# A change to a kernel

A Trainium2 kernel in Tile. Each change is traced through the code before it is run; then its result is given, and at the end why.

## The inputs

From the reference program:

~~~python
D_MODEL = 1024
BATCH = 1
SEQ = 512
DEPTH = 1
N_META = 16
D_MIX = 2 * D_MODEL
EPS = 1e-6
HG_WIDTH = D_MIX // 2
HG_DK = 128
HG_HEADS = HG_WIDTH // 128
HG_DV = HG_WIDTH // HG_HEADS
HG_KEY = HG_HEADS * HG_DK
HG_CHUNK = 16
M2_WIDTH = D_MIX - HG_WIDTH
M2_HEADDIM = 64
M2_HEADS = M2_WIDTH // M2_HEADDIM
M2_STATE = 128
M2_GROUPS = 2
M2_HPG = M2_HEADS // M2_GROUPS
M2_GN = M2_GROUPS * M2_STATE
M2_XBC = M2_WIDTH + 2 * M2_GN
M2_CONV = 4
M2_CHUNK = 64
DT_MIN = 1e-3
DT_MAX = 1e-1
D_FF = 2816
FFN_CONV = 3
PROJ_SIZES = (HG_KEY, HG_KEY, HG_WIDTH, HG_WIDTH, M2_WIDTH, M2_XBC, M2_HEADS)
D_PROJ = sum(PROJ_SIZES)
PROJ_SPLITS = tuple(int(v) for v in np.cumsum(PROJ_SIZES)[:-1])
kernel_name = 'hybrid_hgrn2_mamba2_convffn'
_drawn_inputs = setup_inputs
def setup_inputs(seed: int = 0) -> dict:
    key = jax.random.key(seed)
    ks = jax.random.split(key, 20)
    f32 = jnp.float32
    def nrm(k, shape, scale):
        return scale * jax.random.normal(k, shape, f32)
    def gain(k, shape):
        return 1.0 + 0.05 * jax.random.normal(k, shape, f32)
    dt0 = jnp.exp(jax.random.uniform(ks[8], (DEPTH, M2_HEADS), f32,
                                     minval=math.log(DT_MIN), maxval=math.log(DT_MAX)))
    dt_bias = dt0 + jnp.log(-jnp.expm1(-dt0))
    a_log = jnp.log(jax.random.uniform(ks[9], (DEPTH, M2_HEADS), f32, minval=1.0, maxval=16.0))
    return {
        'x': nrm(ks[0], (BATCH, SEQ, D_MODEL), 1.0),
        'meta_tokens': nrm(ks[1], (N_META, D_MODEL), 1.0),
        'norm1_w': gain(ks[2], (DEPTH, D_MODEL)),
        'w_in': nrm(ks[3], (DEPTH, D_MODEL, D_PROJ), D_MODEL ** -0.5),
        'hg_lb_logits': nrm(ks[4], (DEPTH + 1, HG_KEY), 0.1),
        'hg_norm_w': gain(ks[5], (DEPTH, HG_WIDTH)),
        'm2_conv_w': nrm(ks[6], (DEPTH, M2_CONV, M2_XBC), M2_CONV ** -0.5),
        'm2_conv_b': nrm(ks[7], (DEPTH, M2_XBC), 0.02),
        'm2_dt_bias': dt_bias,
        'm2_a_log': a_log,
        'm2_d': gain(ks[10], (DEPTH, M2_HEADS)),
        'm2_norm_w': gain(ks[11], (DEPTH, M2_WIDTH)),
        'w_out': nrm(ks[12], (DEPTH, D_MIX, D_MODEL), D_MIX ** -0.5),
        'norm2_w': gain(ks[13], (DEPTH, D_MODEL)),
        'ffn_w_up': nrm(ks[14], (DEPTH, D_MODEL, 2 * D_FF), D_MODEL ** -0.5),
        'ffn_conv_w': nrm(ks[15], (DEPTH, FFN_CONV, 2 * D_FF), FFN_CONV ** -0.5),
        'ffn_conv_b': nrm(ks[16], (DEPTH, 2 * D_FF), 0.02),
        'ffn_w_down': nrm(ks[17], (DEPTH, D_FF, D_MODEL), D_FF ** -0.5),
        'final_norm_w': gain(ks[18], (D_MODEL,)),
    }
def setup_inputs(seed=0):
    import zlib
    import numpy as np
    out = dict(_drawn_inputs(seed))
    spreads = {}
    factors = {'hg_lb_logits': 8.0,
     'hg_norm_w': 3.04,
     'm2_conv_b': 3.345,
     'm2_d': 2.7,
     'ffn_conv_b': 4.606}
    for name, (base, spread) in spreads.items():
        noise = np.random.default_rng([zlib.crc32(name.encode()), seed]).standard_normal(out[name].shape)
        drawn = base * np.exp(spread * noise) if base else spread * noise
        out[name] = jnp.asarray(drawn.astype(out[name].dtype))
    for name, factor in factors.items():
        out[name] = (out[name] * factor).astype(out[name].dtype)
    return out
~~~

## The kernel

This version passes the check below.

~~~python
from contextlib import ExitStack
import concourse.bass as bass
import concourse.tile as tile
from concourse import mybir
from concourse._compat import with_exitstack
F32 = mybir.dt.float32
F32R = mybir.dt.float32r
I32 = mybir.dt.int32
AF = mybir.ActivationFunctionType
ALU = mybir.AluOpType
PSUM = bass.MemoryType.PSUM
DRAM = bass.MemoryType.DRAM
P = 128
SEQ = 512
META = 16
NT = META + SEQ
T0 = META - 2
NB = 4
DM = 1024
KD = DM // P
FF = 2816
KF = FF // P
NH = 8
MH = 16
EPS = 1e-6
HALF = 272
O = 512 - HALF
C_N1 = 0
C_LA = C_N1 + KD
C_LB = C_LA + NH
C_HN = C_LB + NH
C_CW = C_HN + NH
C_CB = C_CW + 48
C_D = C_CB + 12
C_MN = C_D + 8
C_N2 = C_MN + 8
C_FW = C_N2 + KD
C_FB = C_FW + 132
C_FN = C_FB + 44
C_BI = C_FN + KD
C_AL = C_BI + MH
C_ALL = C_AL + MH
GBUFS = 67
@with_exitstack
def tile_block(ctx: ExitStack, tc: tile.TileContext, xT, w_in, w_dt, w_out, w_up, w_down,
               par, consts, consti, out, dbg=None):
    nc = tc.nc
    V, A, G, PE = nc.vector, nc.scalar, nc.gpsimd, nc.tensor
    cp = ctx.enter_context(tc.tile_pool(name="cp", bufs=1))
    wp = ctx.enter_context(tc.tile_pool(name="wp", bufs=3))
    gp = ctx.enter_context(tc.tile_pool(name="gp", bufs=GBUFS))
    sp = ctx.enter_context(tc.tile_pool(name="sp", bufs=2))
    pj = ctx.enter_context(tc.tile_pool(name="pj", bufs=2, space=PSUM))
    px = ctx.enter_context(tc.tile_pool(name="px", bufs=4, space=PSUM))
    dp = ctx.enter_context(tc.tile_pool(name="dp", bufs=1, space=DRAM))
    def slot(name, n=NT, dtype=F32, parts=P):
        return gp.tile([parts, n], dtype, tag="g", name=name)
    def bank(name):
        return px.tile([P, 512], F32, tag="px", name=name)
    def banks2(name):
        return pj.tile([P, 1024], F32, tag="pj", name=name)
    def dump(name, ap):
        if dbg is not None and name in dbg:
            nc.sync.dma_start(dbg[name], ap)
    def bc(ap, n):
        return ap.unsqueeze(len(ap.shape)).broadcast_to(list(ap.shape) + [n])
    def blk(b):
        return (0, META) if b == 0 else (META + (b - 1) * P, META + b * P)
    pt = cp.tile([P, C_ALL], F32, name="pt")
    cf = cp.tile([P, 3, P], F32, name="cf")
    maskA = cp.tile([P, P], I32, name="maskA")
    def col(c):
        return pt[:, c:c + 1]
    ident, ones, maskC = cf[:, 0, :], cf[:, 1, :], cf[:, 2, :]
    eps = cp.tile([P, 1], F32, name="eps")
    V.memset(eps, EPS)
    QT, FT, IT, GT, ZT, XT, BT, CT = 0, 8, 16, 24, 32, 40, 48, 50
    order = [BT, CT, XT, XT + 1, XT + 2, XT + 3, BT + 1, CT + 1, XT + 4, XT + 5, XT + 6, XT + 7]
    order += [ZT + j for j in range(8)]
    for h in range(NH):
        order += [FT + h, QT + h, IT + h]
    order += [GT + h for h in range(NH)]
    chunks = [(("in", j), w_in[j], KD) for j in order]
    oorder = [(0, 1), (1, 1), (0, 0), (1, 0)]
    for j in range(2, KD):
        oorder += [(j, 1), (j, 0)]
    chunks += [(("out", j, s), w_out[j][:, s * KD * P:(s + 1) * KD * P], KD) for j, s in oorder]
    for j in range(KF):
        chunks += [(("up", j), w_up[j], KD), (("up", KF + j), w_up[KF + j], KD)]
    for j in range(KD):
        chunks += [(("dn", j, k0), w_down[j][:, k0 * P:(k0 + kc) * P], kc) for k0, kc in ((0, 8), (8, 8), (16, 6))]
    wdone = {}
    wnext = [0]
    def ahead(n, split=1):
        while wnext[0] < min(n, len(chunks)):
            key, src, kc = chunks[wnext[0]]
            name = "_".join(map(str, key))
            with tc.high_priority(offset=100000):
                raw = wp.tile([P, KD * P], F32, tag="raw", name=f"raw_{name}")
                hi = wp.tile([P, KD * P], F32R, tag="whi", name=f"whi_{name}")
                lo = wp.tile([P, KD * P], F32R, tag="wlo", name=f"wlo_{name}")
                step = kc * P // split
                for c in range(0, kc * P, step):
                    d = slice(c, c + step)
                    nc.sync.dma_start(raw[:, d], src[:, d])
                    A.activation(hi[:, d], raw[:, d], AF.Copy)
                    G.tensor_tensor(lo[:, d], raw[:, d], hi[:, d].bitcast(F32), ALU.subtract)
            wdone[key] = (hi, lo)
            wnext[0] += 1
    used = [0]
    def weights(*key):
        used[0] += 1
        ahead(used[0] + 2)
        return wdone.pop(key)
    def product(groups, xh, xl, t0, nk, k0=0):
        for k in range(len(xh)):
            first, last = k0 + k == 0, k0 + k == nk - 1
            for ps, (hi, lo) in groups:
                wh, wl = hi[:, k * P:(k + 1) * P], lo[:, k * P:(k + 1) * P]
                for w, x, s, e in ((wh, xh[k], first, False), (wh, xl[k], False, False), (wl, xh[k], False, last)):
                    for a0, a1 in ((t0, HALF), (HALF, NT)):
                        PE.matmul(ps[:, O + a0:O + a1], w, x[:, a0:a1], start=s, stop=e)
    uh, ul, xt = [], [], []
    for k in range(KD):
        t = slot(f"x{k}")
        if k == 0:
            ahead(1, split=4)
            nc.scalar.dma_start(pt[:], par)
        nc.sync.dma_start(t[:], xT[:, k, :])
        if k == 1:
            ahead(2)
        xt.append(t)
    nc.scalar.dma_start(cf[:], consts)
    wdt = cp.tile([P, KD * 16], F32, name="wdt")
    nc.scalar.dma_start(wdt[:], w_dt)
    nc.scalar.dma_start(maskA[:], consti)
    acc = None
    for k in range(KD):
        hi, lo = slot(f"u{k}_hi", dtype=F32R), slot(f"u{k}_lo", dtype=F32R)
        A.activation(hi[:], xt[k][:], AF.Copy, scale=col(C_N1 + k))
        V.scalar_tensor_tensor(lo[:], xt[k][:], col(C_N1 + k), hi[:].bitcast(F32), ALU.mult, ALU.subtract)
        uh.append(hi)
        ul.append(lo)
        sq = slot(f"sq{k}")
        if k % 2:
            A.activation(sq[:], xt[k][:], AF.Square)
        else:
            G.tensor_tensor(sq[:], xt[k][:], xt[k][:], ALU.mult)
        if acc is None:
            acc = sq
        else:
            V.tensor_tensor(acc[:], acc[:], sq[:], ALU.add)
    first = [banks2("pj_b0"), banks2("pj_c0")]
    w0 = [weights("in", BT), weights("in", CT)]
    product(list(zip(first, w0)), uh, ul, 0, KD)
    rstd1 = slot("rstd1")
    for n, (a0, a1) in enumerate(((0, HALF), (HALF, NT))):
        p = bank(f"psn{n}")
        PE.matmul(p[:, 0:a1 - a0], ones, acc[:, a0:a1], start=True, stop=True)
        A.activation(rstd1[:, a0:a1], p[:, 0:a1 - a0], AF.Ln, bias=eps[:], scale=1.0 / DM)
    A.activation(rstd1[:], rstd1[:], AF.Exp, scale=-0.5)
    count = [2]
    def proj(j, t0=0, ps=None):
        if ps is None:
            assert order[count[0]] == j
            count[0] += 1
            w = weights("in", j)
            ps = banks2(f"pj{j}")
            product([(ps, w)], uh, ul, t0, KD)
        r = slot(f"pr{j}")
        with tc.high_priority(offset=100000):
            V.tensor_tensor(r[:, t0:], ps[:, O + t0:O + NT], rstd1[:, t0:], ALU.mult)
        return r
    wdp = cp.tile([P, KD, P], F32R, name="wdp")
    G.memset(wdp[:].bitcast(F32), 0.0)
    wd3 = wdt[:].rearrange("p (k m) -> p k m", k=KD)
    A.activation(wdp[:, :, 0:16], wd3, AF.Copy)
    V.tensor_tensor(wdp[:, :, 32:48], wd3, wdp[:, :, 0:16].bitcast(F32), ALU.subtract)
    dtx = slot("dtx", parts=MH)
    dtl = slot("dtl", parts=MH)
    for n, (a0, a1) in enumerate(((0, HALF), (HALF, NT))):
        p = bank(f"psd{n}")
        for k in range(KD):
            PE.matmul(p[:, 0:a1 - a0], wdp[:, k, :], uh[k][:, a0:a1], start=k == 0, stop=False)
            PE.matmul(p[:, 0:a1 - a0], wdp[:, k, :], ul[k][:, a0:a1], start=False, stop=k == KD - 1)
        A.activation(dtl[:, a0:a1], p[32:32 + MH, 0:a1 - a0], AF.Copy)
        V.tensor_tensor(dtx[:, a0:a1], p[0:MH, 0:a1 - a0], dtl[:, a0:a1], ALU.add)
    V.tensor_tensor(dtx[:], dtx[:], rstd1[0:MH, :], ALU.mult)
    pst = bank("pst")
    for b in range(NB + 1):
        a0, a1 = blk(b)
        PE.transpose(pst[0:a1 - a0, b * MH:(b + 1) * MH], dtx[:, a0:a1], ident[0:MH, 0:MH])
    dm = cp.tile([P, 4, NB + 1, MH], F32, name="dm")
    x_, e_, z_, p_ = dm[:, 0], dm[:, 1], dm[:, 2], dm[:, 3]
    dt = cp.tile([P, NB + 1, MH], F32, name="dt")
    da = cp.tile([P, NB + 1, MH], F32, name="da")
    acm = cp.tile([P, NB + 1, MH], F32, name="acm")
    V.memset(x_[:, 0, :], 0.0)
    V.tensor_tensor(x_[0:META, 0, :], pst[0:META, 0:MH], pt[0:META, C_BI:C_BI + MH], ALU.add)
    V.tensor_tensor(x_[:, 1:], pst[:, MH:].rearrange("p (b h) -> p b h", h=MH)[:, 0:NB],
                    pt[:, C_BI:C_BI + MH].unsqueeze(1).broadcast_to([P, NB, MH]), ALU.add)
    V.scalar_tensor_tensor(e_, x_, -1.0, x_, ALU.mult, ALU.min)
    A.activation(e_, e_, AF.Exp)
    V.tensor_scalar(z_, e_, 2.0, None, ALU.add)
    V.reciprocal(z_, z_)
    V.tensor_tensor(z_, z_, e_, ALU.mult)
    V.tensor_tensor(e_, z_, z_, ALU.mult)
    V.tensor_scalar(p_, e_, 2.0 / 17, None, ALU.mult)
    for n in (15, 13, 11, 9, 7, 5, 3):
        V.scalar_tensor_tensor(p_, p_, 2.0 / n, e_, ALU.add, ALU.mult)
    V.scalar_tensor_tensor(p_, p_, 2.0, z_, ALU.add, ALU.mult)
    V.scalar_tensor_tensor(dt[:], x_, 0.0, p_, ALU.max, ALU.add)
    na = cp.tile([P, MH], F32, name="na")
    A.activation(na[:], pt[:, C_AL:C_AL + MH], AF.Exp)
    V.scalar_tensor_tensor(da[:], dt[:], -1.0, na[:].unsqueeze(1).broadcast_to([P, NB + 1, MH]), ALU.mult, ALU.mult)
    psa = bank("psa")
    NA = (NB + 1) * MH
    PE.matmul(psa[:, 0:MH], maskC[0:META, :], da[0:META, 0, :], start=True, stop=True)
    PE.matmul(psa[:, MH:NA], maskC, da[:, 1:, :], start=True, stop=True)
    PE.matmul(psa[:, NA:NA + MH], ones[0:META, :], da[0:META, 0, :], start=True, stop=True)
    PE.matmul(psa[:, NA + MH:NA + NB * MH], ones, da[:, 1:NB, :], start=True, stop=True)
    V.tensor_copy(acm[:], psa[:, 0:NA].rearrange("p (b h) -> p b h", h=MH))
    dec = cp.tile([P, NB, MH], F32, name="dec")
    dtd = cp.tile([P, NB, MH], F32, name="dtd")
    pl3 = psa[:, NA:NA + NB * MH].rearrange("p (b h) -> p b h", h=MH)
    V.tensor_tensor(dtd[:], pl3, acm[:, 0:NB, :], ALU.subtract)
    V.tensor_scalar(dtd[:], dtd[:], 0.0, None, ALU.min)
    A.activation(dec[:], pl3, AF.Exp)
    A.activation(dtd[:], dtd[:], AF.Exp)
    V.tensor_tensor(dtd[:], dtd[:], dt[:, 0:NB, :], ALU.mult)
    psr, psr0 = bank("psr"), bank("psr0")
    PE.transpose(psr0[0:MH, 0:META], acm[0:META, 0, :], ident[0:META, 0:META])
    for b in range(NB):
        PE.transpose(psr[0:MH, b * P:(b + 1) * P], acm[:, b + 1, :], ident)
    acr = slot("acr", parts=MH)
    V.tensor_copy(acr[:, 0:META], psr0[0:MH, 0:META])
    V.tensor_copy(acr[:, META:], psr[0:MH, :])
    acum_d = dp.tile([MH, NT], F32, name="acum_d")
    nc.sync.dma_start(acum_d[:], acr[:])
    abs_ = {}
    def load_ab(g):
        for h in range(8 * g, 8 * g + 8):
            abs_[h] = slot(f"ab{h}")
            nc.gpsimd.dma_start(abs_[h][:], acum_d[h:h + 1, :].partition_broadcast(P))
    load_ab(0)
    lbm = cp.tile([P, 3 * NH], F32, name="lbm")
    la, lb2 = pt[:, C_LA:C_LA + NH], pt[:, C_LB:C_LB + NH]
    mx, ea, eb = lbm[:, 0:NH], lbm[:, NH:2 * NH], lbm[:, 2 * NH:3 * NH]
    V.tensor_tensor(mx, la, lb2, ALU.max)
    V.tensor_tensor(ea, la, mx, ALU.subtract)
    V.tensor_tensor(eb, lb2, mx, ALU.subtract)
    A.activation(lbm[:, NH:3 * NH], lbm[:, NH:3 * NH], AF.Exp)
    V.tensor_tensor(eb, eb, ea, ALU.add)
    V.reciprocal(eb, eb)
    lbt = cp.tile([P, 2 * NH], F32, name="lbt")
    V.tensor_tensor(lbt[:, 0:NH], ea, eb, ALU.mult)
    V.tensor_scalar(lbt[:, NH:2 * NH], lbt[:, 0:NH], -1.0, 1.0, ALU.mult, ALU.add)
    def conv4(j, ps=None):
        r = proj(XT + j, ps=ps)
        c = slot(f"cv{j}")
        A.activation(c[:], r[:], AF.Identity, bias=col(C_CB + j), scale=col(C_CW + 36 + j))
        for s in (1, 2, 3):
            V.scalar_tensor_tensor(c[:, s:], r[:, 0:NT - s], col(C_CW + (3 - s) * 12 + j), c[:, s:],
                                   ALU.mult, ALU.add)
        A.activation(c[:], c[:], AF.Silu)
        return c
    ys = [None] * 8
    bts, cts, cbms, xdts, sss = {}, {}, {}, {}, {}
    def mamba_inputs(g):
        bts[g] = conv4(8 + g, first[0] if g == 0 else None)
        cts[g] = conv4(10 + g, first[1] if g == 0 else None)
        for t in range(4):
            ys[4 * g + t] = conv4(4 * g + t)
    def mamba_states(g):
        bt, ct, xs = bts[g], cts[g], ys[4 * g:4 * g + 4]
        cbm = slot(f"cbm{g}")
        psc, psm = bank(f"psc{g}"), bank(f"psm{g}")
        G.memset(cbm[:, 0:META], 0.0)
        PE.matmul(psm[0:META, 0:META], bt[:, 0:META], ct[:, 0:META], start=True, stop=True)
        for b in range(1, NB + 1):
            a0, a1 = blk(b)
            PE.matmul(psc[:, a0 - META:a1 - META], bt[:, a0:a1], ct[:, a0:a1], start=True, stop=True)
        V.tensor_tensor(cbm[0:META, 0:META], psm[0:META, 0:META], maskC[0:META, 0:META], ALU.mult)
        V.tensor_tensor(cbm[:, META:].rearrange("p (b i) -> p b i", b=NB),
                        psc[:].rearrange("p (b i) -> p b i", b=NB),
                        maskC.unsqueeze(1).broadcast_to([P, NB, P]), ALU.mult)
        btk = slot(f"btk{g}", 512)
        psb = bank(f"psb{g}")
        for b in range(NB):
            a0, a1 = blk(b)
            PE.transpose(psb[0:a1 - a0, b * P:(b + 1) * P], bt[:, a0:a1], ident)
        A.activation(btk[0:META, 0:P], psb[0:META, 0:P], AF.Copy)
        A.activation(btk[:, P:], psb[:, P:], AF.Copy)
        hs_ = slice(8 * g, 8 * g + 8)
        def h8(ap):
            return ap.rearrange("p (h d) -> p h d", h=8)
        xdt, ss = [], []
        for b in range(NB + 1):
            a0, a1 = blk(b)
            n = a1 - a0
            psx = bank(f"psx{g}_{b}")
            for t in range(4):
                PE.transpose(psx[0:n, t * P:(t + 1) * P], xs[t][:, a0:a1], ident)
            d = slot(f"xdt{g}_{b}", 512)
            V.tensor_tensor(h8(d[0:n, :]), h8(psx[0:n, :]), bc(dt[0:n, b, hs_], 64), ALU.mult)
            xdt.append(d)
            if b == NB:
                break
            d = slot(f"xdc{g}_{b}", 512)
            V.tensor_tensor(h8(d[0:n, :]), h8(psx[0:n, :]), bc(dtd[0:n, b, hs_], 64), ALU.mult)
            psu = bank(f"psu{g}_{b}")
            PE.matmul(psu[:], btk[0:n, b * P:(b + 1) * P], d[0:n, :], start=True, stop=True)
            s = slot(f"ss{g}_{b}", 512)
            if b == 0:
                A.activation(s[:], psu[:], AF.Copy)
            else:
                G.tensor_tensor(h8(s[:]), h8(ss[-1][:]), bc(dec[:, b, hs_], 64), ALU.mult)
                V.tensor_tensor(s[:], s[:], psu[:], ALU.add)
            ss.append(s)
        cbms[g], xdts[g], sss[g] = cbm, xdt, ss
    def mamba_heads(g):
        ct, cbm, xdt, ss = cts[g], cbms[g], xdts[g], sss[g]
        psym = bank(f"psym{g}")
        for t in range(4):
            psy = bank(f"psy{g}_{t}")
            for e in range(2):
                hg = 2 * t + e
                h = 8 * g + hg
                ab = abs_[h]
                L = slot(f"L{h}")
                for b in range(NB + 1):
                    a0, a1 = blk(b)
                    a0 = max(a0, T0)
                    V.tensor_scalar(L[:, a0:a1], ab[:, a0:a1], acm[:, b, h:h + 1], 0.0,
                                    ALU.subtract, ALU.min)
                A.activation(L[:, T0:], L[:, T0:], AF.Exp)
                A.activation(ab[:, META:], ab[:, META:], AF.Exp)
                V.tensor_tensor(L[:, T0:], L[:, T0:], cbm[:, T0:], ALU.mult)
                G.tensor_tensor(ab[:, META:], ab[:, META:], ct[:, META:], ALU.mult)
                q0 = 64 * e
                hc = slice(64 * hg, 64 * hg + 64)
                PE.matmul(psym[q0:q0 + 64, 2 * t:2 * t + 2], xdt[0][0:META, hc], L[0:META, T0:META],
                          start=True, stop=True)
                for b in range(1, NB + 1):
                    a0, a1 = blk(b)
                    dst = psy[q0:q0 + 64, a0 - META:a1 - META]
                    PE.matmul(dst, xdt[b][:, hc], L[:, a0:a1], start=True, stop=False)
                    PE.matmul(dst, ss[b - 1][:, hc], ab[:, a0:a1], start=False, stop=True)
            y = ys[4 * g + t]
            dcol = col(C_D + 4 * g + t)
            V.scalar_tensor_tensor(y[:, T0:META], y[:, T0:META], dcol, psym[:, 2 * t:2 * t + 2],
                                   ALU.mult, ALU.add)
            V.scalar_tensor_tensor(y[:, META:], y[:, META:], dcol, psy[:], ALU.mult, ALU.add)
            dump(f"y{4 * g + t}", y[:])
    obh, obl = [], []
    def mamba_norm(g):
        acc = None
        for j in range(4 * g, 4 * g + 4):
            z = proj(ZT + j, T0)
            A.activation(z[:, T0:], z[:, T0:], AF.Silu)
            y = ys[j]
            G.tensor_tensor(y[:, T0:], y[:, T0:], z[:, T0:], ALU.mult)
            A.activation(z[:, T0:], y[:, T0:], AF.Square)
            if acc is None:
                acc = z
            else:
                G.tensor_tensor(acc[:, T0:], acc[:, T0:], z[:, T0:], ALU.add)
        p0, p1 = bank(f"pg{g}"), bank(f"pgm{g}")
        PE.matmul(p0[:], ones, acc[:, META:], start=True, stop=True)
        PE.matmul(p1[:, 0:2], ones, acc[:, T0:META], start=True, stop=True)
        r = slot(f"rg{g}")
        A.activation(r[:, T0:META], p1[:, 0:2], AF.Ln, bias=eps[:], scale=1.0 / 512)
        A.activation(r[:, META:], p0[:], AF.Ln, bias=eps[:], scale=1.0 / 512)
        A.activation(r[:, T0:], r[:, T0:], AF.Exp, scale=-0.5)
        for j in range(4 * g, 4 * g + 4):
            y = ys[j]
            V.scalar_tensor_tensor(y[:, T0:], y[:, T0:], col(C_MN + j), r[:, T0:], ALU.mult, ALU.mult)
            hi, lo = slot(f"ob{j}_hi", dtype=F32R), slot(f"ob{j}_lo", dtype=F32R)
            A.activation(hi[:, T0:], y[:, T0:], AF.Copy)
            G.tensor_tensor(lo[:, T0:], y[:, T0:], hi[:, T0:].bitcast(F32), ALU.subtract)
            dump(f"ob{j}", y[:])
            obh.append(hi)
            obl.append(lo)
    mamba_inputs(0)
    mamba_states(0)
    mamba_heads(0)
    load_ab(1)
    mamba_inputs(1)
    mamba_states(1)
    mamba_heads(1)
    mamba_norm(0)
    mamba_norm(1)
    bS = cp.tile([P, NT], F32, name="bS")
    G.memset(bS[:], 0.0)
    G.memset(bS[:].rearrange("p (c t) -> p c t", t=16)[:, :, 15:16], 1.0)
    bP = [cp.tile([P, NT], F32, name=f"bP{i}") for i in range(2)]
    sc_t = [cp.tile([P, 512], F32, name=f"sc{i}") for i in range(2)]
    scm_t = [cp.tile([META, 2], F32, name=f"scm{i}") for i in range(2)]
    dd_t = [cp.tile([P, 36], F32, name=f"dd{i}") for i in range(2)]
    rq_t = [cp.tile([P, 2, 33], F32, name=f"rq{i}") for i in range(2)]
    for i in range(2):
        for t in (bP[i], sc_t[i], scm_t[i], dd_t[i]):
            G.memset(t[:], 0.0)
        G.memset(rq_t[i][:], 1.0)
    gb = cp.tile([P, 6, 32], F32, name="gb")
    G.memset(gb[:], 0.0)
    for i, n in enumerate((8, 4, 2)):
        G.memset(gb[:, i, :].rearrange("p (a c) -> p a c", c=n)[:, :, 0:1], 1.0)
        G.memset(gb[:, 3 + i, :].rearrange("p (a c) -> p a c", c=n)[:, :, n - 1:n], 1.0)
    def ch(ap):
        return ap.rearrange("p (c t) -> p c t", t=16)
    def vw(ap, n, lo):
        return ap.rearrange("p (a t) -> p a t", t=n)[:, :, lo:lo + n // 2].rearrange("p a (c t) -> p a c t", t=16)
    os_ = []
    def hgrn_head(h):
        i = h % 2
        f = proj(FT + h)
        A.activation(f[:], f[:], AF.Sigmoid)
        V.tensor_scalar(f[:], f[:], lbt[:, NH + h:NH + h + 1], lbt[:, h:h + 1], ALU.mult, ALU.add)
        q = proj(QT + h, T0)
        A.activation(q[:, T0:], q[:, T0:], AF.Silu)
        v = proj(IT + h)
        k = slot(f"k{h}")
        V.tensor_scalar(k[:], f[:], -1.0, 1.0, ALU.mult, ALU.add)
        V.tensor_copy(ch(bP[i][:])[:, :, 0:1], ch(f[:])[:, :, 0:1])
        pp = slot(f"pp{h}")
        V.tensor_tensor_scan(pp[:], f[:], bP[i][:], 0.0, ALU.mult, ALU.max)
        sf = slot(f"sf{h}")
        G.memset(sf[:, NT - 1:NT], 1.0)
        V.tensor_tensor_scan(sf[:, 0:NT - 1][:, ::-1], f[:, 1:NT][:, ::-1], bS[:, 0:NT - 1][:, ::-1], 1.0,
                             ALU.mult, ALU.max)
        V.tensor_tensor(q[:, T0:], q[:, T0:], pp[:, T0:], ALU.mult)
        V.tensor_tensor(k[:], k[:], sf[:], ALU.mult)
        dd, rq = dd_t[i], rq_t[i]
        V.tensor_copy(dd[:, 1:34].unsqueeze(2), ch(pp[:])[:, :, 15:16])
        V.reciprocal(rq[:, 0, 1::2], dd[:, 2:34:2])
        V.reciprocal(rq[:, 1, 0::2], dd[:, 1:34:2])
        sd = sp.tile([P, 6, 32], F32, tag="sd", name=f"sd{h}")
        for n in range(3):
            V.tensor_tensor_scan(sd[:, n, :], dd[:, 1:33], gb[:, n, :], 0.0, ALU.mult, ALU.max)
            V.tensor_tensor_scan(sd[:, 3 + n, ::-1], dd[:, 3:35][:, ::-1], gb[:, 3 + n, ::-1], 0.0,
                                 ALU.mult, ALU.max)
        d128 = sp.tile([P, NB], F32, tag="d128", name=f"d128_{h}")
        V.tensor_tensor(d128[:], sd[:, 0, 7::8], dd[:, 9:34:8], ALU.mult)
        qA, kA = slot(f"qA{h}", 512), slot(f"kA{h}")
        q_ = q[:, META:]
        k_ = k[:, META:]
        V.tensor_tensor(ch(qA[:]), ch(q_), bc(rq[:, 0, 1:], 16), ALU.mult)
        G.tensor_tensor(ch(kA[:]), ch(k[:]), bc(rq[:, 1, :], 16), ALU.mult)
        q128, k128 = slot(f"qS{h}", 512), slot(f"kS{h}", 384)
        V.tensor_tensor(ch(q128[:]), ch(q_), bc(sd[:, 0, :], 16), ALU.mult)
        G.tensor_tensor(ch(k128[:]), ch(k_[:, 0:384]), bc(sd[:, 3, 0:24], 16), ALU.mult)
        qB, kB, qC, kC = (slot(f"{n}{h}", 256) for n in ("qB", "kB", "qC", "kC"))
        def part(i, n, lo):
            return bc(sd[:, i, :].rearrange("p (a c) -> p a c", c=n)[:, :, lo:lo + n // 2], 16)
        def packed(t, c):
            return t[:].rearrange("p (a c t) -> p a c t", c=c, t=16)
        V.tensor_tensor(packed(qB, 2), vw(q_, 64, 32), part(2, 4, 2), ALU.mult)
        V.tensor_tensor(packed(kB, 2), vw(k_, 64, 0), part(5, 4, 0), ALU.mult)
        V.tensor_tensor(packed(qC, 4), vw(q_, 128, 64), part(1, 8, 4), ALU.mult)
        V.tensor_tensor(packed(kC, 4), vw(k_, 128, 0), part(4, 8, 0), ALU.mult)
        pv, pk, pm = bank(f"pv{h}"), bank(f"pk{h}"), bank(f"pm{h}")
        PE.transpose(pm[0:META, 0:P], v[:, 0:META], ident)
        for b in range(1, NB + 1):
            a0, a1 = blk(b)
            PE.transpose(pv[:, (b - 1) * P:b * P], v[:, a0:a1], ident)
        PE.transpose(pm[0:META, P:2 * P], k[:, 0:META], ident)
        for b in range(1, NB):
            PE.transpose(pk[:, (b - 1) * P:b * P], k128[:, (b - 1) * P:b * P], ident)
        vk0 = sp.tile([META, 2 * P], F32, tag="vk0", name=f"vk0_{h}")
        vt, kt = slot(f"vt{h}", 512), slot(f"kt{h}", 384)
        A.activation(vk0[:], pm[0:META, 0:2 * P], AF.Copy)
        A.activation(vt[:], pv[:], AF.Copy)
        A.activation(kt[:], pk[:, 0:384], AF.Copy)
        pS = bank(f"pS{h}")
        S = slot(f"S{h}", 512)
        PE.matmul(pS[:, 0:P], vk0[:, P:2 * P], vk0[:, 0:P], start=True, stop=True)
        for b in range(1, NB):
            PE.matmul(pS[:, b * P:(b + 1) * P], kt[:, (b - 1) * P:b * P], vt[:, (b - 1) * P:b * P],
                      start=True, stop=True)
        A.activation(S[:, 0:P], pS[:, 0:P], AF.Copy)
        for b in range(1, NB):
            V.scalar_tensor_tensor(S[:, b * P:(b + 1) * P], S[:, (b - 1) * P:b * P], d128[:, b - 1:b],
                                   pS[:, b * P:(b + 1) * P], ALU.mult, ALU.add)
        sc, scm = sc_t[i], scm_t[i]
        pa, pb = bank(f"pa{h}"), bank(f"pb{h}")
        PE.matmul(pm[0:META, 256:258], kA[:, 0:META], q[:, T0:META], start=True, stop=True)
        for b in range(NB):
            c = b * P
            PE.matmul(pa[:, c:c + P], kA[:, META + c:META + c + P], qA[:, c:c + P], start=True, stop=True)
        for b in range(NB):
            c, d = b * P, slice(b * 64, (b + 1) * 64)
            PE.matmul(pb[0:64, c:c + 64], kC[:, d], qC[:, d], start=True, stop=True)
            PE.matmul(pb[64:128, c:c + 64], kB[:, d], qB[:, d], start=True, stop=True)
        V.copy_predicated(scm[:], maskA[0:META, T0:META], pm[0:META, 256:258])
        s3 = sc[:].rearrange("p (b r) -> p b r", b=NB)
        V.copy_predicated(s3, maskA[:].unsqueeze(1).broadcast_to([P, NB, P]), pa[:].rearrange("p (b r) -> p b r", b=NB))
        b3 = pb[:].rearrange("p (b r) -> p b r", b=NB)
        V.tensor_copy(s3[0:64, :, 64:128], b3[0:64, :, 0:64])
        V.tensor_copy(s3[0:32, :, 32:64], b3[64:96, :, 0:32])
        V.tensor_copy(s3[64:96, :, 96:128], b3[96:128, :, 32:64])
        po = bank(f"po{h}")
        PE.matmul(pm[:, 288:290], vk0[:, 0:P], scm[:], start=True, stop=True)
        for b in range(1, NB + 1):
            c = (b - 1) * P
            PE.matmul(po[:, c:c + P], vt[:, c:c + P], sc[:, c:c + P], start=True, stop=False)
            PE.matmul(po[:, c:c + P], S[:, c:c + P], q128[:, c:c + P], start=False, stop=True)
        o = slot(f"o{h}")
        A.activation(o[:, T0:META], pm[:, 288:290], AF.Copy)
        A.activation(o[:, META:], po[:], AF.Copy)
        dump(f"o{h}", o[:])
        os_.append(o)
    rs_d = dp.tile([NH, NT], F32, name="rs_d")
    def hgrn_norm(h0):
        p0, p1 = bank(f"ph{h0}"), bank(f"phm{h0}")
        for e in range(4):
            o = os_[h0 + e]
            sq = slot(f"osq{h0 + e}")
            A.activation(sq[:, T0:], o[:, T0:], AF.Square)
            PE.matmul(p0[32 * e:32 * e + 32, :], ones[:, 0:32], sq[:, META:], start=True, stop=True)
            PE.matmul(p1[32 * e:32 * e + 32, 0:2], ones[:, 0:32], sq[:, T0:META], start=True, stop=True)
        r = slot(f"rh{h0}")
        A.activation(r[:, T0:META], p1[:, 0:2], AF.Ln, bias=eps[:], scale=1.0 / P)
        A.activation(r[:, META:], p0[:], AF.Ln, bias=eps[:], scale=1.0 / P)
        A.activation(r[:, T0:], r[:, T0:], AF.Exp, scale=-0.5)
        for e in range(4):
            h = h0 + e
            o = os_[h]
            nc.gpsimd.dma_start(rs_d[h:h + 1, T0:], r[32 * e:32 * e + 1, T0:])
            rb = slot(f"rb{h}")
            nc.gpsimd.dma_start(rb[:, T0:], rs_d[h:h + 1, T0:].partition_broadcast(P))
            V.scalar_tensor_tensor(o[:, T0:], o[:, T0:], col(C_HN + h), rb[:, T0:], ALU.mult, ALU.mult)
    for h in range(NH):
        hgrn_head(h)
        if h % 4 == 3:
            hgrn_norm(h - 3)
    oah, oal = [], []
    for h in range(NH):
        o = os_[h]
        sg = proj(GT + h, T0)
        A.activation(sg[:, T0:], sg[:, T0:], AF.Silu)
        V.tensor_tensor(o[:, T0:], o[:, T0:], sg[:, T0:], ALU.mult)
        hi, lo = slot(f"oa{h}_hi", dtype=F32R), slot(f"oa{h}_lo", dtype=F32R)
        A.activation(hi[:, T0:], o[:, T0:], AF.Copy)
        V.tensor_tensor(lo[:, T0:], o[:, T0:], hi[:, T0:].bitcast(F32), ALU.subtract)
        dump(f"oa{h}", o[:])
        oah.append(hi)
        oal.append(lo)
    hs, u2h, u2l = [], [], []
    pos = {}
    acc = None
    for j, s in oorder:
        w = weights("out", j, s)
        if s:
            pos[j] = banks2(f"pout{j}")
            product([(pos[j], w)], obh, obl, T0, 2 * KD)
            continue
        product([(pos[j], w)], oah, oal, T0, 2 * KD, KD)
        xr = slot(f"xr{j}")
        nc.scalar.dma_start(xr[:, T0:], xT[:, j, T0:])
        V.tensor_tensor(xr[:, T0:], xr[:, T0:], pos[j][:, O + T0:O + NT], ALU.add)
        dump(f"h{j}", xr[:])
        hs.append(xr)
        hi, lo = slot(f"u2h{j}", dtype=F32R), slot(f"u2l{j}", dtype=F32R)
        A.activation(hi[:, T0:], xr[:, T0:], AF.Copy, scale=col(C_N2 + j))
        V.scalar_tensor_tensor(lo[:, T0:], xr[:, T0:], col(C_N2 + j), hi[:, T0:].bitcast(F32),
                               ALU.mult, ALU.subtract)
        u2h.append(hi)
        u2l.append(lo)
        sq = slot(f"hsq{j}")
        A.activation(sq[:, T0:], xr[:, T0:], AF.Square)
        if acc is None:
            acc = sq
        else:
            V.tensor_tensor(acc[:, T0:], acc[:, T0:], sq[:, T0:], ALU.add)
    rstd2 = slot("rstd2")
    def second_norm():
        for n, (a0, a1) in enumerate(((T0, HALF), (HALF, NT))):
            p = bank(f"psn2_{n}")
            PE.matmul(p[:, 0:a1 - a0], ones, acc[:, a0:a1], start=True, stop=True)
            A.activation(rstd2[:, a0:a1], p[:, 0:a1 - a0], AF.Ln, bias=eps[:], scale=1.0 / DM)
        A.activation(rstd2[:, T0:], rstd2[:, T0:], AF.Exp, scale=-0.5)
    def conv3(j):
        w = weights("up", j)
        ps = banks2(f"pup{j}")
        product([(ps, w)], u2h, u2l, T0, KD)
        if j == 0:
            second_norm()
        r = slot(f"fr{j}")
        V.tensor_tensor(r[:, T0:], ps[:, O + T0:O + NT], rstd2[:, T0:], ALU.mult)
        c = slot(f"fc{j}", 512)
        A.activation(c[:], r[:, META:], AF.Identity, bias=col(C_FB + j), scale=col(C_FW + 88 + j))
        for s in (1, 2):
            V.scalar_tensor_tensor(c[:], r[:, META - s:NT - s], col(C_FW + (2 - s) * 44 + j), c[:],
                                   ALU.mult, ALU.add)
        return c
    ah, al = [], []
    for j in range(KF):
        c = conv3(j)
        A.activation(c[:], c[:], AF.Silu)
        c2 = conv3(KF + j)
        V.tensor_tensor(c2[:], c2[:], c[:], ALU.mult)
        hi, lo = slot(f"ac{j}_hi", 512, F32R), slot(f"ac{j}_lo", 512, F32R)
        A.activation(hi[:], c2[:], AF.Copy)
        V.tensor_tensor(lo[:], c2[:], hi[:].bitcast(F32), ALU.subtract)
        ah.append(hi)
        al.append(lo)
    def down(ps, ws, d):
        for (hi, lo), k0, kc in ws:
            for k in range(kc):
                wh, wl = hi[:, k * P:(k + 1) * P], lo[:, k * P:(k + 1) * P]
                xh, xl = ah[k0 + k][:, d], al[k0 + k][:, d]
                PE.matmul(ps, wh, xh, start=k0 + k == 0, stop=False)
                PE.matmul(ps, wh, xl, start=False, stop=False)
                PE.matmul(ps, wl, xh, start=False, stop=k0 + k == KF - 1)
    acc = slot("facc", 512)
    for j in range(KD):
        ws = [(weights("dn", j, k0), k0, kc) for k0, kc in ((0, 8), (8, 8), (16, 6))]
        hh = hs[j]
        sq = slot(f"fsq{j}", 512) if j else acc
        for d in ([slice(0, 512)] if j < KD - 1 else [slice(0, 256), slice(256, 512)]):
            n = d.stop - d.start
            dh = slice(META + d.start, META + d.stop)
            ps = bank(f"pdn{j}_{d.start}")
            down(ps[:, 0:n], ws, d)
            V.tensor_tensor(hh[:, dh], hh[:, dh], ps[:, 0:n], ALU.add)
            A.activation(sq[:, d], hh[:, dh], AF.Square)
            if j:
                V.tensor_tensor(acc[:, d], acc[:, d], sq[:, d], ALU.add)
            if j < KD - 1:
                continue
            p = bank(f"psn3_{d.start}")
            PE.matmul(p[:, 0:n], ones, acc[:, d], start=True, stop=True)
            r = slot(f"rstd3_{d.start}", n)
            A.activation(r[:], p[:, 0:n], AF.Ln, bias=eps[:], scale=1.0 / DM)
            A.activation(r[:], r[:], AF.Exp, scale=-0.5)
            for k in range(KD):
                V.scalar_tensor_tensor(hs[k][:, dh], hs[k][:, dh], col(C_FN + k), r[:], ALU.mult, ALU.mult)
                (nc.sync if k % 2 else nc.scalar).dma_start(out[k * P:(k + 1) * P, d], hs[k][:, dh])
def layout(x, meta_tokens, norm1_w, w_in, hg_lb_logits, hg_norm_w, m2_conv_w, m2_conv_b, m2_dt_bias,
           m2_a_log, m2_d, m2_norm_w, w_out, norm2_w, ffn_w_up, ffn_conv_w, ffn_conv_b, ffn_w_down,
           final_norm_w):
    import numpy as np
    c = np.ascontiguousarray
    def tiles(w):
        K, M = w.shape
        return c(w.reshape(K // P, P, M // P, P).transpose(2, 1, 0, 3)).reshape(M // P, P, K)
    def cols(v):
        return v.reshape(-1, P).T
    wi = w_in[0]
    h = np.concatenate([meta_tokens, x[0]], axis=0)
    main = 6656
    par = [cols(norm1_w[0]), cols(hg_lb_logits[0]), cols(hg_lb_logits[1]), cols(hg_norm_w[0])]
    par += [cols(m2_conv_w[0, k]) for k in range(4)] + [cols(m2_conv_b[0])]
    par += [cols(np.repeat(m2_d[0], 64)), cols(m2_norm_w[0]), cols(norm2_w[0])]
    par += [cols(ffn_conv_w[0, k]) for k in range(3)] + [cols(ffn_conv_b[0]), cols(final_norm_w)]
    par += [np.tile(m2_dt_bias, (P, 1)), np.tile(m2_a_log, (P, 1))]
    i = np.arange(P)
    consts = np.zeros((P, 3, P), np.float32)
    consts[:, 0] = np.eye(P)
    consts[:, 1] = 1.0
    consts[:, 2] = i[:, None] <= i[None, :]
    consti = ((i[:, None] // 32 == i[None, :] // 32) & (i[:, None] <= i[None, :])).astype(np.int32)
    return {
        "xT": c(h.T.reshape(KD, P, NT).transpose(1, 0, 2)),
        "w_in": tiles(wi[:, :main]),
        "w_dt": c(wi[:, main:].reshape(KD, P, MH).transpose(1, 0, 2)).reshape(P, KD * MH),
        "w_out": tiles(w_out[0]),
        "w_up": tiles(ffn_w_up[0]),
        "w_down": tiles(ffn_w_down[0]),
        "par": c(np.concatenate(par, axis=1)),
        "consts": consts,
        "consti": consti,
    }
_INS = ["xT", "w_in", "w_dt", "w_out", "w_up", "w_down", "par", "consts", "consti"]
def kernel(**inputs):
    import numpy as _np
    import concourse.bacc as _bacc
    import concourse.tile as _tile
    from concourse import mybir as _mybir
    from concourse.bass_utils import run_bass_kernel_spmd as _run
    laid = layout(**{k: _np.asarray(v) for k, v in inputs.items()})
    nc = _bacc.Bacc("TRN2", target_bir_lowering=False, num_devices=1)
    arrays, args = {}, []
    for name in _INS:
        a = laid[name]
        arrays[f"in_{name}_dram"] = a
        args.append(nc.dram_tensor(f"in_{name}_dram", a.shape, _mybir.dt.from_np(a.dtype), kind="ExternalInput").ap())
    args.append(nc.dram_tensor("out_0_dram", (DM, SEQ), F32, kind="ExternalOutput").ap())
    with _tile.TileContext(nc, schedule_with_timeline_sim=True) as tc:
        tile_block(tc, *args)
    r = _run(nc, [arrays], core_ids=[0])
    got = r.results[0]["out_0_dram"]
    return _np.ascontiguousarray(got.T).reshape(1, SEQ, DM)
~~~

## The check

Each version is built for the chip and then run in the instruction-level simulator with its race detector on. The run must end, and the outputs must be finite and agree with the reference within bounds. A version can fail by a data race, a semaphore race, a deadlock, NaN or inf, wrong values, a read of memory that it has not written, or a refusal by the build. The simulator fills memory that was never written with NaN and refuses most reads of bytes that still belong to an earlier tile. Tile gives a tile its slot at its first write; tiles of one tag take their slots in the order in which the code first writes them, while other ready work may be reordered; a deadlock over slots is found when the kernel is built. The race detector takes semaphore waits and drains, with what follows from them, as order. Queue order serves between TensorE's matmuls and transposes, except in the row-tile case below; on another engine it does not order a compute instruction's write after an earlier compute instruction's read, whatever the distance. It also counts as data races, when nothing orders them, two engines on one PSUM bank and 32-partition quadrant, reads included; two matmuls from different row tiles of one tiling mode into one bank and quadrant; and two Pool instructions in which different Q7 cores both read or both write the same 16 partitions, the cores being counted from each operand's start partition. A wait on an engine's compute instruction covers its earlier compute instructions. Most reads of SBUF or PSUM bytes last written under another tensor's name are refused, padding included.

## Change 1, to the kernel above

~~~diff
--- before.py
+++ after.py
@@ -40,7 +40,7 @@
 C_BI = C_FN + KD
 C_AL = C_BI + MH
 C_ALL = C_AL + MH
-GBUFS = 67
+GBUFS = 61
 @with_exitstack
 def tile_block(ctx: ExitStack, tc: tile.TileContext, xT, w_in, w_dt, w_out, w_up, w_down,
                par, consts, consti, out, dbg=None):
@@ -167,7 +167,7 @@
             w = weights("in", j)
             ps = banks2(f"pj{j}")
             product([(ps, w)], uh, ul, t0, KD)
-        r = slot(f"pr{j}")
+        r = gp.tile([P, NT], F32, tag="pr", name=f"pr{j}", bufs=6)
         with tc.high_priority(offset=100000):
             V.tensor_tensor(r[:, t0:], ps[:, O + t0:O + NT], rstd1[:, t0:], ALU.mult)
         return r
~~~

### Trace

1. Hunk 1 lowers `GBUFS` from 67 to 61, the slot count of tag `"g"` in pool `gp`. Hunk 2 moves `pr{j}` in `proj` from `slot` (tag `"g"`) to a new tag `"pr"` in the same pool, with `bufs=6`, shape `[P, NT]` F32. No PSUM bank, index or engine changes.

2. Space: a slot of either tag is 528 × 4 = 2112 bytes. Before it was 67 × 2112; now it is 61 × 2112 + 6 × 2112, the same. No growth.

3. Operands and writers of `r`: `V.tensor_tensor(r[:, t0:], ps..., rstd1...)` writes SBUF from one PSUM and one SBUF input, as before. With t0 = `T0` columns 0 to 13 stay unwritten. Users of such tiles (Z, Q, G) read `[:, T0:]` or `META:`; `kA` takes `k`, made from `f` with t0 = 0. Coverage holds.

4. Do six `"pr"` slots suffice? `conv4` holds one at a time. `mamba_norm` holds `acc` (the first z) and the current z: two. `hgrn_head` holds `f`, `q`, `v`: three, and nothing in them waits for a later head's `pr`. `sg` is one. Six is ample.

5. Tag `"g"` without `pr`, early phases. Base: `uh`, `ul` 16 and `rstd1` 1 = 17. Mamba states for g = 1: 17 + 4 old `ys` + 8 `ab` + 6 conv outputs + cbm, btk, 5 xdt, 4 ss, 1 xdc = 47. HGRN, head 7: 17 + 16 `ob` + 7 `o` = 40, plus about 10 work tiles = 50. Gate loop, h = 6: 33 + 2 `o` + 14 `oa` = 49. All are under 61.

6. Output projection: `ob` 16 + `oa` 16 = 32. At j = 6: 21 tiles of `xr`, `u2h`, `u2l`, plus `acc` and `hsq6`, gives 55. It fits. At j = 7 the `ob` and `oa` readers precede the write of `xr7`.

7. FFN: persistent tiles are `hs` 8 (read in the down loop), `u2h` 8, `u2l` 8 (read by every `product([(ps, w)], u2h, u2l, T0, KD)` up to chunk 43), `rstd2` 1 = 25. Each j appends `ac{j}_hi` and `ac{j}_lo`, read by `down`. Before trip j the live count is 25 + 2j. No tile here uses tag `"pr"`, so its six slots lie idle.

8. First trip, j = 0: 25, then fr0, fc0, fr22, fc22: small. Middle trip j = 10: 45 plus at most 3. Last trip by this count: 25 + 42 = 67 before `fr21`, already the old limit. How did 67 slots hold?

9. The products write PSUM and need no `"g"` slot. With `pj` at bufs=2 the order is pup20, pup42, pup21, pup43. At j = 20, 65 are live; fr20 and fc20 make 67, fr20 frees, fr42 makes 67 again. `fc42` then waits, but pup20 and pup42 have both been read out, so the products of pup21 and pup43 run. They are the last readers of `u2h` and `u2l`; 16 slots come back. So 67 was just enough, with the end of the up projection in reach.

10. The same with 61. At j = 17, 25 + 34 = 59 live. `fr17` makes 60, `fc17` 61; `fr17` frees, `fr39` makes 61. `conv3(39)` now needs `fc39` while `fc17` is live (its reader `c2 * c` needs `fc39`) and `fr39` is live (read to make `fc39`). All 61 are held.

11. Can anything free a slot? `pj` lets the products of pup18 and pup40 run ahead, but chunks 19 to 21 and 41 to 43 still need `u2h` and `u2l`. Pup19 needs pup18 read out by `fr18`, which comes after `fc39` in the tag's first-write order. `rstd2` is needed by `fr18`. `hs` and the `ac` tiles are read in the down loop, which needs `ac21`. No release is possible; the cycle is closed on every schedule.

12. `second_norm` at j = 0 writes `rstd2` before `fr0`; its `acc` frees afterwards, so it adds nothing to the count at j = 17.

13. Weighing: the new tag itself is sound and the space is unchanged. The `"g"` tag has lost six slots that the FFN used, where no `pr` tile lives. The forecast is a deadlock over slots, found as the kernel is built, ahead of any value or race being met.

Verdict before the run: it deadlocks (chance of passing: 3 in 100).

### Result

The version deadlocked.

~~~text
DeadlockException: Deadlock detected!
Tile fc39_8169 (needed by I-8170, InstActivation from kernel.py::592) is waiting for a slot of tag 'g' of pool 'gp' (bufs=61); all of that tag's slots are held by ac0_hi_5998, ac0_lo_5999, ac10_hi_7278, ac10_lo_7279, ac11_hi_7406, ac11_lo_7407, ac12_hi_7534, ac12_lo_7535, ac13_hi_7662, ac13_lo_7663, ac14_hi_7790, ac14_lo_7791, ac15_hi_7918, ac15_lo_7919, ac16_hi_8046, ac16_lo_8047, ac1_hi_6126, ac1_lo_6127, ac2_hi_6254, ac2_lo_6255, ac3_hi_6382, ac3_lo_6383, ac4_hi_6510, ac4_lo_6511, ac5_hi_6638, ac5_lo_6639, ac6_hi_6766, ac6_lo_6767, ac7_hi_6894, ac7_lo_6895, ac8_hi_7022, ac8_lo_7023, ac9_hi_ [cut]
Tile pup19_8312 (needed by I-8313, InstMatmult from kernel.py::122) is waiting for a slot of tag 'pj' of pool 'pj' (bufs=2); all of that tag's slots are held by pup18_8184, pup40_8246.
Tile whi_up_42_8369 (needed by I-8372, InstActivation from kernel.py::106) is waiting for a slot of tag 'whi' of pool 'wp' (bufs=3); all of that tag's slots are held by whi_up_19_8179, whi_up_20_8307, whi_up_41_8241.
Tile raw_dn_0_0_8562 (needed by I-8565, InstDMACopy from kernel.py::105) is waiting for a slot of tag 'raw' of pool 'wp' (bufs=3); all of that tag's slots are held by raw_up_21_8434, raw_up_42_8368, raw_up_43_8496.
If the tiles on a line above must be live at the same time, raise bufs= for their tag or give some of them another tag.
  line 690, in kernel: with _tile.TileContext(nc, schedule_with_timeline_sim=True) as tc:
~~~

## Trying a fix

Step 10 found it: `fc39` waits on tag `g`, bufs=61, with 59 persistent tiles plus `fc17` and `fr39`. The visible `ac` names fit; the message is cut. Six long-lived FFN tiles must use the idle `pr` slots; `ac0` to `ac2`, hi and lo, are exactly six.

~~~diff
--- before.py
+++ after.py
@@ -601,5 +601,7 @@
         c2 = conv3(KF + j)
         V.tensor_tensor(c2[:], c2[:], c[:], ALU.mult)
-        hi, lo = slot(f"ac{j}_hi", 512, F32R), slot(f"ac{j}_lo", 512, F32R)
+        tag, nb = ("pr", 6) if j < 3 else ("g", GBUFS)
+        hi = gp.tile([P, 512], F32R, tag=tag, name=f"ac{j}_hi", bufs=nb)
+        lo = gp.tile([P, 512], F32R, tag=tag, name=f"ac{j}_lo", bufs=nb)
         A.activation(hi[:], c2[:], AF.Copy)
         V.tensor_tensor(lo[:], c2[:], hi[:].bitcast(F32), ALU.subtract)
~~~

Before trip 20 tag `g` holds 25 + 34 = 59 tiles. `fr20` and `fc20` make 61, `fr20` frees, and `fr42` makes 61 again; the products of `pup21` and `pup43` can then run and release 16 slots. All `sg` tiles precede `ac0`, so `pr` is free for its six. Each `ac` tile needs 2048 bytes of a 2112-byte slot, so space is unchanged. The boundary remains tight, with a small risk from the altered schedule. Chance of passing: 92 in 100.

The patched version passed the check.

The run confirms that the slot deadlock is gone and that no other fault showed, though the patched version was not run on a chip. The patch cures the fault for the check. It gives up a tag `"pr"` kept for `proj` results alone. "Six long-lived FFN tiles must use the idle `pr` slots" is too strong: by the code's count, giving `fr{j}` and `fc{j}` tag `"pr"` should also do; that was not run.

## Why change 1 failed

Rule, from the check's text and the message: slots of one tag are given in first-write order, and a tile that waits for a slot of a full tag, none of which can be released, is a deadlock. Before the change the FFN had all 67 slots under one tag: `fc42` first waited at j = 20, when the last readers of `u2h` and `u2l` could still run. An idle slot of tag `"pr"` cannot serve a waiting tile of tag `"g"`.

On a chip. The build stops while the instructions are being ordered, so no program exists and nothing reaches a chip.

The trace in hindsight. The forecast of a deadlock was right. Steps 7 to 11 decided it, and they hold: the count 25 + 2j, the stall of `fc39` at 61 held slots, and the finding that nothing releases a slot. Step 9 explains why the old limit of 67 worked; the kernel before the change passed with it. The patched version, which lets the FFN use all 61 + 6 slots, passed too.

To carry over. When slots are moved from a shared tag to a new one, recount the shared tag in every phase, above all in those where the new tag is idle, and follow the first blocked tile to see whether any last reader can still run.
